# A change to a kernel

A Trainium2 kernel in raw Bass. Each change is traced through the code before it is run; then its result is given, and at the end why.

## The inputs

From the reference program:

~~~python
D_MODEL = 1024
BATCH = 1
SEQ = 256
DEPTH = 1
D_PLE = 256
M_HEADS = 4
M_QK = 128
M_V = 256
M_WIDTH = M_HEADS * M_V
M_CHUNK = 64
CONV_W = 4
A_HEADS = 8
A_DH = 64
A_WIDTH = A_HEADS * A_DH
IDX_HEADS = 8
IDX_DH = 64
TOPK_MAX = 256
Q_BLOCK = 128
REL_BUCKETS = 32
REL_MAX_DIST = 128
D_MIX = M_WIDTH + A_WIDTH
EPS = 1e-6
PROJ_SIZES = [
    M_HEADS * M_QK,
    M_HEADS * M_QK,
    M_WIDTH,
    M_WIDTH,
    M_WIDTH,
    2 * M_HEADS,
    A_WIDTH,
    A_WIDTH,
    A_WIDTH,
    A_WIDTH,
    IDX_HEADS * IDX_DH,
    IDX_DH,
    IDX_HEADS,
]
PROJ_TOTAL = int(sum(PROJ_SIZES))
SPLIT_POINTS = [int(v) for v in np.cumsum(PROJ_SIZES)[:-1]]
DEPTH_2 = 2
N_MIXERS = 4
GATHER_CHUNK = 16
MAX_POS_OFFSET = 4096
MLA_HEADS = 8
MLA_NOPE = 128
MLA_ROPE = 64
MLA_V = 128
MLA_Q_RANK = 256
MLA_KV_RANK = 256
ROPE_BASE = 10000.0
MOBA_HEADS = 8
MOBA_HD = 128
MOBA_BLOCK = 256
MOBA_TOPK = 3
NSA_HEADS = 8
NSA_GROUPS = 2
NSA_HD = 128
NSA_CMP_LEN = 32
NSA_CMP_STRIDE = 16
def setup_inputs(seed=0):
    out = dict(first_inputs(seed))
    for name, value in second_inputs(seed + 1).items():
        if name != "x":
            out[name + "_2"] = value
    return out
def setup_inputs(seed=0):
    import zlib
    import numpy as np
    out = dict(_drawn_inputs(seed))
    spreads = {}
    factors = {'ffn_conv_b_2': 8.0, 'mla_q_norm_2': 8.0, 'mla_kv_norm_2': 8.0}
    for name, (base, spread) in spreads.items():
        noise = np.random.default_rng([zlib.crc32(name.encode()), seed]).standard_normal(out[name].shape)
        drawn = base * np.exp(spread * noise) if base else spread * noise
        out[name] = __import__('jax').numpy.asarray(drawn.astype(out[name].dtype))
    for name, factor in factors.items():
        out[name] = (out[name] * factor).astype(out[name].dtype)
    return out
~~~

## The kernel

This version passes the check below. Parts that the changes do not touch are left out, as marked.

~~~python
import numpy as np
import concourse.bass as bass
from concourse import mybir
from contextlib import ExitStack
BIG = 1e30
COLS = [("norm_in", 8), ("conv_w", 32), ("fconv_w", 132), ("fconv_b", 44), ("q_norm", 2), ("kv_norm", 2),
        ("mod_b", 96), ("c", 8), ("b_gate", 2), ("inv_freq", 1), ("sign", 1), ("nf", 8), ("ln", 64)]
CONSTS = [("ident", 128), ("ones", 256), ("cm", 256), ("cmT", 256)]
def spans(table):
    out, at = {}, 0
    for name, n in table:
        out[name] = (at, at + n)
        at += n
    return out, at
COL_AT, NCOL = spans(COLS)
CONST_AT, NCONST = spans(CONSTS)
LAG = 1
DELAY = 2
P0, P1, P2, P3, P4, P5 = 0, .5, .25, 0, 0, .0
SHARE = 0.5
D1 = 1.05
# ... lines 22 to 27 stand in the diff
        self.sem, self.count, self.items, self.seen = sem, 0, [], {}
    def wait(self, tokens):
        for t in tokens:
            if t is None:
                continue
            if isinstance(t, list):
                self.wait(t)
                continue
            sem, value = t
            if self.seen.get(sem.name, 0) < value:
                self.seen[sem.name] = value
                self.items.append((None, (sem, value), None, None, 0))
    def op(self, tokens, fn, *args, **kw):
        self.wait(tokens)
        self.count += 1
        self.items.append((fn, args, kw, self.sem, 1))
        return self.sem, self.count
    def quiet(self, tokens, fn, *args, **kw):
        self.wait(tokens)
        self.items.append((fn, args, kw, None, 0))
    def dma(self, tokens, sem, value, fn, *args, **kw):
        self.wait(tokens)
        self.items.append((fn, args, kw, sem, 16))
        return sem, value
    def emit(self, eng):
        for fn, args, kw, sem, by in self.items:
            if fn is None:
                eng.wait_ge(*args)
            elif sem is None:
                fn(*args, **kw)
            else:
                fn(*args, **kw).then_inc(sem, by)
# ... lines 60 to 62 left out
        self.ap, self.free = ap, []
# ... lines 64 to 76 left out
        s.free = tokens
        self.spots.insert(0, s)
        return s
    def get(self):
        s = min((x for x in self.spots if x.free is not None), key=lambda x: x.since)
        s.last, s.free = s.free, None
        return s
def build(nc, D, out):
    f32, f32r, i32 = mybir.dt.float32, mybir.dt.float32r, mybir.dt.int32
    ALU, ACT, AX = mybir.AluOpType, mybir.ActivationFunctionType, mybir.AxisListType
    MUL, ADD, SUB, MAX, MIN = ALU.mult, ALU.add, ALU.subtract, ALU.max, ALU.min
    ctx = ExitStack()
    with ctx:
        def sb(name, cols, dt=f32):
            return ctx.enter_context(nc.sbuf_tensor(name, [128, cols], dt))
        def sem(name):
            return ctx.enter_context(nc.semaphore(name))
        P, V, A, G, S = (Queue(sem(n)) for n in ("s_pe", "s_dve", "s_act", "s_pool", "s_sp"))
        ve, ac, po, pe = nc.vector, nc.scalar, nc.gpsimd, nc.tensor
# ... lines 96 to 98 left out
        for i, r_ in enumerate(raw.spots):
            r_.sem, r_.count = sem(f"s_w{i}"), 0
        def more_raw(ap, tokens):
            r_ = raw.add(ap, tokens)
            r_.sem, r_.count = sem(f"s_w{len(raw.spots) - 1}"), 0
        wsp = sb("wsp", NW * 2048, f32r)
        parts_ = Turn([wsp[:, i * 2048:(i + 1) * 2048] for i in range(NW)])
        def load(src, n=1024):
            s = raw.get()
            s.count += 16
            return s, S.dma(s.last, s.sem, s.count, nc.sync.dma_start, s.ap[:, 0:n], src)
        def rows(name, off, n):
            return load(bass.AP(D[name].tensor, off, [[0, 128], [1, n]]), n)
        class Stream:
# ... lines 113 to 115 left out
            def fetch(self):
                name, u, n = self.plan[len(self.ready) + len(self.loads)]
                self.loads.append(load(D[name][u][:, 0:n], n))
            def prepare(self):
# ... lines 120 to 126 left out
                self.ready.append([name, u, w, hi, lo, [th, tr], r, n])
            def low(self):
                name, u, w, hi, lo, toks, r, n = self.ready[self.lows]
                self.turn += self.pool
                if self.turn >= 1:
                    self.turn -= 1
                    tl = G.op(toks, po.tensor_tensor, lo, r.ap[:, 0:n], hi.bitcast(f32), SUB)
# ... lines 134 to 162 left out
            def beside(self, gen, rate):
                t = [gen, rate, 0.0]
                self.tasks.append(t)
                return t
# ... lines 167 to 171 left out
        psum = Turn([ctx.enter_context(nc.psum_tensor(f"ps{i}", [128, 512], f32))[:, :] for i in range(8)])
        cst = sb("cst", NCONST)
        cols = sb("cols", NCOL)
        X = sb("X", 2048)[:, :].rearrange("p (t n) -> p t n", t=2)
# ... lines 176 to 186 left out
        gscr = nc.dram_tensor("gscr", [8, 128, 383], f32, kind="Internal").ap()
# ... lines 188 to 205 left out
        class Parts:
# ... lines 207 to 212 left out
            def part(self, a, b):
# ... lines 214 to 216 left out
        s_in = [sem(f"s_in{i}") for i in range(7)]
        s_rb = sem("s_rb")
        xsrc = D["x"].rearrange("(t p) n -> t p n", t=2)
        t_x = [S.dma([], s_in[2], 16, nc.sync.dma_start, X[:, 0, :], xsrc[0])]
        t_cst = S.dma([], s_in[0], 16, nc.sync.dma_start, cst[:, 0:384], D["consts"][:, 0:384])
        t_x.append(S.dma([], s_in[5], 16, nc.sync.dma_start, X[:, 1, :], xsrc[1]))
        t_cols = S.dma([], s_in[1], 16, nc.sync.dma_start, cols[:, :], D["cols"])
        relb = tiny(8)
# ... lines 225 to 228 left out
        def plan(name, n, cols_=1024):
            units.extend((name, u, cols_) for u in range(n))
# ... lines 231 to 240 left out
        units.extend(("w_out", u, 1024) for u in range(6, 12))
# ... lines 242 to 245 left out
        for g in range(2):
            units.extend([("mla_uk", g, 1024), ("mla_uq", 2 * g, 1024), ("mla_uq", 2 * g + 1, 1024)])
        plan("mla_o", 8)
        for i in range(2):
            if i == 1:
                plan("moba_v", 8)
                for h in range(0, 8, 2):
                    for n_ in ("q", "k"):
                        units.extend((f"moba_{n_}", h + e, 1024) for e in range(2))
                plan("moba_o", 8)
            for u in range(11):
                for n_ in ("a", "b"):
                    units.extend((f"ffn_{n_}{i}", 2 * u + e, 1024) for e in range(2))
                if u:
                    units.extend((f"ffn_o{i}", 2 * u - 2 + e, 1024) for e in range(2))
            units.extend((f"ffn_o{i}", 20 + e, 1024) for e in range(2))
        W = Stream(units)
        for _ in range(3):
            W.fetch()
        t_cst2 = S.dma([], s_in[6], 16, nc.sync.dma_start, cst[:, 384:NCONST], D["consts"][:, 384:NCONST])
        def mm(tokens, o, l, r, start, stop, mark=False, group=True):
            if mark:
                return P.op(tokens, pe.matmul, o, l, r, start=start, stop=stop)
            P.quiet(tokens, pe.matmul, o, l, r, start=start, stop=stop)
        def mm3(tokens, o, l, r, start, stop, mark=False):
            (lh, ll), (rh, rl) = l, r
            mm(tokens, o, lh, rh, start, False)
            mm([], o, lh, rl, False, False)
            return mm([], o, ll, rh, False, stop, mark)
        def proj_b(x, nk, name, first, blocks, evac, outer=False):
            per = 8 // nk
            if outer:
                got = [W.next(name, first + j) for j in range(2)]
                b = psum.get()
# ... lines 280 to 289 left out
            for j in range(2 if outer else 0, blocks):
                if j % per == 0:
                    w, hi, lo, tw = W.next(name, first + j // per)
                if j % 2 == 0:
                    b = psum.get()
# ... lines 295 to 303 left out
        def proj_a(x, nk, name, first, blocks, evac, tail=False, before=None):
            nq = nk // 2
            for cb in range(blocks):
                bs = [psum.get(), psum.get()]
# ... lines 308 to 329 left out
        def split(f, hi, lo, tokens, pool=False):
            t1 = A.op(tokens, ac.copy, hi, f)
            if pool:
                t2 = G.op([t1], po.tensor_tensor, lo, f, hi.bitcast(f32), SUB)
# ... lines 334 to 336 left out
        def transposed(src, deps, dst, nk, scale=None, shift=None, need=None, order=None, apart=False):
# ... lines 338 to 340 left out
            def low_part():
                k, s, t1 = pending.pop(0)
                if k == 4:
                    t2 = G.op([t1], po.tensor_tensor, dst.lo2[k // 2], s.ap, dst.hi2[k // 2].bitcast(f32), SUB)
# ... lines 345 to 349 left out
            if apart:
                for k in range(0, nk, 2):
                    banks[k] = psum.get()
                    for i in range(2):
                        P.quiet([dep(0, k), banks[k].last, t_cst], pe.transpose,
                                banks[k].ap[:, i * 256:i * 256 + 128], src(0, k + i), ID)
            for k in order or range(0, nk, 2):
                b = banks[k] if apart else psum.get()
                for i in range(2):
                    for t in range(1 if apart else 0, 2):
                        o = b.ap[:, i * 256 + t * 128:i * 256 + (t + 1) * 128]
                        if i == 1 and t == 1:
                            last = P.op([dep(t, k), b.last, t_cst], pe.transpose, o, src(t, k + i), ID)
                        else:
                            P.quiet([dep(t, k), b.last, t_cst], pe.transpose, o, src(t, k + i), ID)
                if scale is None:
# ... lines 366 to 368 left out
                elif shift is None:
                    t1 = [A.op([last, need], ac.activation, dst.hi[k + i], b.ap[:, i * 256:(i + 1) * 256],
                               ACT.Copy, scale=scale(k + i)) for i in range(2)]
                    for i in range(2):
                        t2 = V.op([t1, need], ve.scalar_tensor_tensor, dst.lo[k + i], b.ap[:, i * 256:(i + 1) * 256],
                                  scale(k + i), dst.hi[k + i].bitcast(f32), MUL, SUB)
                        dst.dep[k + i] = [t1, t2]
                    b.free = [t2]
                else:
                    s = wk.get()
                    for i in range(2):
                        o, f = s.ap[:, i * 256:(i + 1) * 256], b.ap[:, i * 256:(i + 1) * 256]
                        if k == 6:
                            t1 = A.op([last, s.last, need], ac.activation, o, f, ACT.Identity, bias=shift(k + i),
                                      scale=scale(k + i))
                        else:
                            t1 = V.op([last, s.last, need], ve.tensor_scalar, o, f, scale(k + i), shift(k + i),
# ... lines 386 to 388 left out
                    pending.append((k, s, t1))
# ... lines 390 to 397 left out
        def rsqrt(src, o, n, scale, eps, tokens):
            t = V.op(tokens, ve.tensor_scalar, o, src, scale, eps, MUL, ADD)
            return G.op([t, t_hn], po.tensor_tensor, o, o, half_neg[:, 0:n], ALU.pow)
# ... lines 401 to 404 left out
                return V.op(tokens, ve.tensor_copy, o, i)
            return A.op(tokens, ac.copy, o, i)
        XT = Parts(XTr, 0, 8)
        qkT = grid(take(2048), 8)
        GTf = take(2048)
        GT = grid(GTf, 2)
        aqk = grid(take(2048), 8)
        azT = grid(take(1024), 4)
        iqT = grid(take(1024), 4)
        ikT = take(256)
        mv = take(2 * 4 * 258).rearrange("p (t h n) -> p t h n", t=2, h=4)
        avf = take(1024)
        av = grid(avf, 2)
        scr = take(2816)
        MX = Parts(ra, 0, 12)
        TB = grid(ra[:, 6144:8192], 8)
        sel, onehot = azT[0:4, 0:2, :].rearrange("p k n -> p (k n)"), av[0:32, 0, 0:384]
        ss = tiny(2)
# ... lines 423 to 433 stand in the diff
        S.dma([], s_in[3], 32, nc.sync.dma_start, posi[:, 0:256],
              bass.AP(D["pos_r"].tensor, 0, [[0, 128], [1, 256]]))
        S.dma([], s_in[3], 48, nc.sync.dma_start, posi[:, 256:258], D["pos_c"])
# ... lines 437 to 452 stand in the diff
        ct = V.op([ct], ve.scalar_tensor_tensor, cact, cact, 1.0, cc_, ADD, MUL)
        ct = V.op([ct], ve.tensor_scalar, cact, cact, 0.5, None, MUL)
        t_mod = {}
        MCi = [[tiny(32), tiny(16)], [tiny(32), tiny(16)]]
        r2_used = {}
        ones_r = sb("ones_r", 128, f32r)
        mr = sb("mr", 1024, f32r)
        t_or = A.op([t_cst], ac.copy, ones_r[:, :], ones[:, 0:128])
        def modulation():
            done, mr_free = [], []
            for i in range(2):
                mc, ab = MCi[i]
                for m in range(6):
                    pa = pp_ = None
                    for k in range(8):
                        w, tw = load(D["mod_w"][(i * 6 + m) * 8 + k])
                        if k % 2 == 0:
                            if k == 0:
# ... lines 471 to 475 left out
                        elif k == 1:
                            pp_ = A.op([tw, ct, done], ac.activation, acc[1], w.ap, ACT.Copy, scale=cact[:, k:k + 1])
                            w.free = [pp_]
                        else:
                            t1 = A.op([tw, ct], ac.activation, w.ap, w.ap, ACT.Copy, scale=cact[:, k:k + 1])
                            pp_ = G.op([t1, pp_], po.tensor_tensor, acc[1], acc[1], w.ap, ADD)
                            w.free = [pp_]
                        yield
                    t0 = G.op([pa, pp_], po.tensor_tensor, acc[0], acc[0], acc[1], ADD)
# ... lines 485 to 490 left out
                    if row:
                        br, tb = rows("mod_b", i * 6144 + m * 1024, 1024)
                    for cb in range(2):
# ... lines 494 to 501 left out
                        b = psum.get()
                        if row:
                            mm([t2, t_or, b.last], b.ap, ones_r[:, :], mr[:, 0:512], True, False)
                            last = mm([], b.ap, ones_r[:, :], mr[:, 512:1024], False, True, True)
                            t = V.op([last, tb, r2_used.get(r) if i else None], ve.tensor_tensor, R2[:, r, cs],
                                     b.ap, br.ap[:, cs], ADD)
                        else:
                            for k in range(4):
                                o = b.ap[:, 2 * k:2 * k + 2]
                                mm([t2, t_or, b.last], o, mr[:, k * 128:(k + 1) * 128], ones_r[:, 0:2], True, False)
                                last = mm([], o, mr[:, 512 + k * 128:640 + k * 128], ones_r[:, 0:2], False, True,
# ... lines 513 to 522 left out
                    elif m in (1, 4):
# ... lines 524 to 526 left out
                        if n >= 0:
                            g_, b_ = K("ln", n * 16, 8), K("ln", n * 16 + 8, 8)
                            o_ = ab[:, 0:8] if m == 1 else ab[:, 8:16]
                            t = V.op([t], ve.tensor_tensor, o_, a_, b_, MUL)
                            t = V.op([t], ve.tensor_tensor, s_, s_, o_, ADD)
                        else:
                            g_ = K("nf", 0, 8)
                        t = V.op([t], ve.tensor_tensor, a_, a_, g_, MUL)
                        t_mod[i, m] = [t]
                    yield
        mod = W.beside(modulation(), R[0])
        def until(key):
            while key not in t_mod:
                next(mod[0])
            return t_mod[key]
        d_b1 = {}
        def ev_iq(j, n, b, last):
            if j < 4:
                t = A.op([last], ac.activation, iqT[:, j:j + 2, :], grid(b.ap, 2), ACT.Copy)
                d_b1["iq", j] = d_b1["iq", j + 1] = t
            else:
                t = A.op([last], ac.activation, ikT, b.ap[:, 0:256], ACT.Copy)
# ... lines 549 to 554 stand in the diff
            c = slice(k * 96, (k + 1) * 96)
            last = mm3([tw, XT.dep[k], bw.last], bw.ap[0:96, 0:256], (hi[:, c], lo[:, c]), (XT.hi[k], XT.lo[k]),
                       k == 0, k == 7, k == 7)
        W.done(w, last)
        srow = scr[0:4, 1536:2816]
        ARr, FS, BC, MR, NM = (srow[:, i * 256:(i + 1) * 256] for i in range(5))
        iwT = wk.get()
        iw = tiny(16)
        t_fs = V.op([last, t_cols], ve.tensor_scalar, FS, bw.ap[32:36, 0:256], K("b_gate", 1)[0:4, :], None, ADD)
        t_iT = A.op([t_fs, iwT.last], ac.activation, iwT.ap[64:72, 0:256], bw.ap[64:72, 0:256], ACT.Copy,
                    scale=8.0 ** -0.5)
        t_li = V.op([t_iT], ve.tensor_scalar, ARr, bw.ap[0:4, 0:256], K("b_gate", 0)[0:4, :], None, ADD)
        bw.free = [t_li]
        t_nm, t_ar, t_bm = [], [], []
        def gates():
            t = V.op([t_fs], ve.scalar_tensor_tensor, BC, FS, -1.0, FS, MUL, MAX)
            yield
            t = A.op([t], ac.activation, BC, BC, ACT.Exp, scale=-1.0)
            yield
            t = V.op([t], ve.tensor_scalar, BC, BC, 1.0, None, ADD)
            t2 = V.op([t_fs], ve.tensor_scalar, FS, FS, 0.0, None, MIN)
            yield
            t = A.op([t], ac.activation, BC, BC, ACT.Ln)
            yield
            t = V.op([t, t2], ve.tensor_tensor, FS, FS, BC, SUB)
            t = V.op([t, t_cst], ve.tensor_tensor_scan, BC, ones[0:4, 0:256], FS, 0.0, MUL, ADD)
            yield
            t = V.op([t, t_li], ve.tensor_tensor, ARr, ARr, BC, SUB)
            t_ar.append(t)
            t = V.op([t], ve.tensor_tensor_scan, MR, ARr, ARr, 0.0, MAX, MAX)
# ... lines 585 to 591 stand in the diff
            for t in range(2):
                P.quiet([t_bm, b.last, t_cst], pe.transpose, b.ap[:, t * 4:t * 4 + 4],
                        MR[:, t * 128:(t + 1) * 128], ID[0:4, 0:4])
                last = P.op([t_ar], pe.transpose, b.ap[:, 8 + t * 4:12 + t * 4],
                            ARr[:, t * 128:(t + 1) * 128], ID[0:4, 0:4])
            t_em = A.op([last], ac.activation, em, b.ap[:, 0:8], ACT.Exp, scale=-1.0)
            t_ac = V.op([t_em], ve.tensor_copy, acol, b.ap[:, 8:16])
            b.free = [t_ac]
            return t_em, t_ac
        wsel = [None, None]
        t_sel = [None, None]
        def indexer():
            yield
            b = psum.get()
            for t in range(2):
                last = P.op([t_iT, b.last, t_cst], pe.transpose, b.ap[:, t * 8:t * 8 + 8],
                            iwT.ap[64:72, t * 128:(t + 1) * 128], ID[64:72, 64:72])
            iwT.free = [last]
            t_iw = A.op([last], ac.copy, iw, b.ap[:, 0:16])
            b.free = [t_iw]
            for t in range(2):
                n = 128 * (t + 1)
                sc = [scr[:, (2 * t + q) * 256:(2 * t + q) * 256 + 256] for q in range(2)]
                prev = None
                for hs in ((0, 2), (1, 3), (4, 6), (5, 7)):
                    b = psum.get()
                    for e, h in enumerate(hs):
                        r = slice(64 * (h % 2), 64 * (h % 2) + 64)
                        last = mm([d_b1["iq", h // 2], d_b1["ik"], b.last], b.ap[:, e * n:(e + 1) * n],
                                  iqT[r, h // 2, t * 128:(t + 1) * 128], ikT[r, 0:n], True, True, e == 1)
                    s = wk.get()
                    t1 = A.op([last, s.last], ac.activation, s.ap[:, 0:2 * n], b.ap[:, 0:2 * n], ACT.Relu,
                              scale=0.125)
                    b.free = [t1]
                    for e, h in enumerate(hs):
                        prev = V.op([t1, t_iw, prev, t_cst2, tg], ve.scalar_tensor_tensor, sc[0][:, 0:n],
# ... lines 628 to 639 left out
                t_sel[t] = V.op([t1, t_cst2], ve.tensor_tensor, sc[1][:, 0:n], sc[1][:, 0:n],
# ... lines 641 to 643 left out
        idx = W.beside(indexer(), 1.0)
# ... lines 645 to 651 left out
        def ev_mqk(j, n, b, last):
            fr = []
            s, th = wk.get(), wk.get()
            t0 = [A.op([last, s.last, t_cols], ac.activation, s.ap[:, i * 256:(i + 1) * 256],
                       b.ap[:, i * 256:(i + 1) * 256], ACT.Copy, scale=K("conv_w", 24 + j + i)) for i in range(n)]
            for i in range(n):
                fr.append(conv(s.ap[:, i * 256:(i + 1) * 256], b.ap[:, i * 256:(i + 1) * 256], j + i,
                               t0))
            t = A.op([fr, th.last], ac.activation, th.ap, s.ap, ACT.Tanh, scale=0.5)
# ... lines 661 to 666 left out
        W.pool = P1
        proj_b(XT, 8, "w_mqk", 0, 8, ev_mqk)
        W.pool = P2
        d_mv, d_av, d_g = {}, {}, {}
        t_one = [G.op([], po.memset, mv[:, t, :, 256:257], 1.0) for t in range(2)]
# ... lines 672 to 682 left out
        def mlstm():
            t_em, t_ac = gate_columns()
            yield
            for h in range(4):
                ST = []
                for j in range(2):
                    n = 256 - 128 * j
                    b = psum.get()
                    mm([t_nm, t_misc, b.last], b.ap[:, 0:n], sel[:, h * 128:h * 128 + 128],
                       NM[:, j * 128:256], True, True)
                    last = mm([d_b1["qk", 4 + h], d_b1["qk", h]], b.ap[:, 256:256 + n],
# ... lines 694 to 702 left out
                    ST.append((s, t1))
                    yield
                for t in range(2):
                    b = psum.get()
                    for j in range(t + 1):
                        c = (t - j) * 128
                        last = mm([ST[j][1], d_mv[j, h], t_one, b.last], b.ap[:, 0:257], ST[j][0].ap[:, c:c + 128],
# ... lines 710 to 716 left out
                    t1 = A.op([t1], ac.activation, o, b.ap[:, 0:256], ACT.Copy, scale=rdn[:, i:i + 1])
                    b.free = [t1]
                    s = pt.get()
                    d_h[i] = A.op([t1, s.last], ac.activation, s.ap, o, ACT.Square, accum_out=hss[:, i:i + 1])
# ... lines 721 to 726 left out
        W.finish(gts)
        lstm = W.beside(mlstm(), D1)
        def ev_aqk(j, n, b, last):
            t = A.op([last], ac.activation, aqk[:, j:j + 2, :], grid(b.ap, 2), ACT.Copy,
                     scale=0.125 if j < 4 else 1.0)
# ... lines 732 to 742 left out
        def ev_az(j, n, b, last):
            o = azT[:, j:j + 2, :]
            t = A.op([last], ac.activation, o, grid(b.ap, 2), ACT.Tanh, scale=0.5)
# ... lines 746 to 749 left out
        def attention(score, add_bias, value, dh, finish, may=lambda h: True, lag=3, ahead=None):
            items = [(h, t) for h in range(8) for t in range(2)]
            Ps, PTs, outs = {}, {}, {}
            def first(i):
                h, t = items[i]
                n = 128 * (t + 1)
                b = psum.get()
# ... lines 757 to 761 left out
                t2 = V.op([t1], ve.tensor_reduce, nmx[:, i:i + 1], p, AX.X, MAX, negate=True)
                t3 = A.op([t2], ac.activation, p, p, ACT.Exp, bias=nmx[:, i:i + 1], accum_out=smx[:, i:i + 1])
                Ps[i] = s, t3
            def norm(i):
                s, t3 = Ps[i]
                p = s.ap[:, 0:128 * (items[i][1] + 1)]
                t4 = V.op([t3], ve.reciprocal, smx[:, i:i + 1], smx[:, i:i + 1])
                t5 = V.op([t4], ve.tensor_scalar, p, p, smx[:, i:i + 1], None, MUL)
                Ps[i] = s, t5
            def second(i):
                h, t = items[i]
                s, tk = Ps[i]
                b = psum.get()
# ... lines 775 to 782 left out
            def third(i):
# ... lines 784 to 786 left out
                if t == 0 and h % per == 0:
                    outs["b"] = psum.get()
                b = outs["b"]
                r0 = (h % per) * dh
                for j in range(t + 1):
                    vt, l = value(j, h)
                    last = mm([tk, vt, b.last], b.ap[r0:r0 + dh, t * 128:(t + 1) * 128], l,
# ... lines 794 to 815 left out
        def score1(h, t, n, b):
            r = slice(64 * (h % 2), 64 * (h % 2) + 64)
            return mm([d_b1["aqk", h // 2], d_b1["aqk", 4 + h // 2], b.last], b.ap[:, 0:n],
                      aqk[r, h // 2, t * 128:(t + 1) * 128], aqk[r, 4 + h // 2, 0:n], True, True, True)
        bmt = Turn([scr[:, 1024 + q * 256:1280 + q * 256] for q in range(5)])
# ... lines 821 to 823 left out
        def ahead1(h, t):
            n = 128 * (t + 1)
            s = bmt.get()
            biases.append((s, G.op([t_TB, t_sel[t], s.last], po.tensor_tensor, s.ap[:, 0:n],
                                   TB[:, h, 256 - n:256].bitcast(f32), wsel[t][:, 0:n], ADD)))
# ... lines 829 to 843 left out
        dsa = W.beside(attention(score1, bias1, lambda j, h: (d_av[j], av[:, j, h * 64:(h + 1) * 64]), 64, fin1,
                                 ahead=ahead1), D2)
        def ev_moz(t, cb, b, last):
            c, z = cb // 2, cb % 2
            g = GT[:, t, c * 512:(c + 1) * 512]
            if not z:
                d_g[t, c] = A.op([last, dXT], ac.activation, g, b.ap, ACT.Tanh, scale=0.5)
                return [d_g[t, c]]
            if t == 0:
                mns[c] = rows("m_norm", c * 512, 512)
            mn, tmn = mns[c]
            s = wk.get()
            t1 = A.op([last, s.last], ac.activation, s.ap, b.ap, ACT.Tanh, scale=0.5)
            t2 = V.op([t1], ve.scalar_tensor_tensor, s.ap, s.ap, 1.0, b.ap, ADD, MUL)
            t3 = V.op([t2, d_g[t, c]], ve.scalar_tensor_tensor, g, g, 1.0, s.ap, ADD, MUL)
            s.free = [t3]
            t4 = V.op([t3, tmn], ve.tensor_tensor, g, g, mn.ap[:, 0:512], MUL)
            if t == 1:
                mn.free = [t4]
            d_g[t, c] = t4
# ... lines 864 to 866 left out
        proj_a(XT, 8, "w_moz", 0, 2, ev_moz)
        def gated(c):
            for t in range(2):
                for h in (2 * c, 2 * c + 1):
                    o = hm[:, t * 4 + h, :]
                    d = V.op([t_r, d_g[t, c]], ve.scalar_tensor_tensor, o, o, hss[:, t * 4 + h:t * 4 + h + 1],
                             GT[:, t, h * 256:(h + 1) * 256], MUL, MUL)
                d_hm[t] = d
        def gated_out(c):
            m = MX.part(4 * c, 4 * c + 4)
            m.hi2, m.lo2 = MX.hi2[2 * c:2 * c + 2], MX.lo2[2 * c:2 * c + 2]
            transposed(lambda t, k: hm[:, t * 4 + 2 * c + k // 2, (k % 2) * 128:(k % 2) * 128 + 128], d_hm, m, 4)
            MX.dep[4 * c:4 * c + 4] = m.dep
        d_hm = [None, None]
        gated(0)
        proj_a(XT, 8, "w_moz", 8, 2, lambda t, cb, b, l: ev_moz(t, 2 + cb, b, l),
               before=lambda cb, q: gated_out(0) if (cb, q) == (0, 1) else None)
        gated(1)
# ... lines 885 to 891 stand in the diff
                gated_out(1)
                W.finish(dsa)
            if q == 4:
                d = split(pT.rearrange("p k n -> p (k n)"), PT2.hi2[0], PT2.lo2[0], [t_misc, MX.dep[8:12]])
                PT2.dep = [d, d]
        PT2 = Parts(ra, 6144, 2)
        proj_a(MX, 12, "w_out", 0, 1, ev_wo, False, before_out)
        pl = {}
        PL = aqk.rearrange("p k n -> p (k n)").rearrange("p (t n) -> p t n", t=2)
        ple_end = []
        def ev_ple(t, cb, b, last):
            o = PL[:, t, cb * 512:(cb + 1) * 512]
            t1 = A.op([last, MX.dep[8:12]], ac.copy, o, b.ap)
            pl[t, cb] = t1
            ple_end[:] = [last]
            return [t1]
        proj_a(PT2, 2, "w_ple", 0, 2, ev_ple)
        cosT, sinT, posf = scr[:, 0:256], scr[:, 256:512], scr[:, 512:770]
        dist = grid(scr[:, 770:1282], 2)
        t_tab, t_dist = [], []
        def tables():
            t_pf = V.op([t_misc, MX.dep[8:12]], ve.tensor_copy, posf, posi[:, 0:258])
# ... lines 914 to 921 left out
            for tab, quarter in ((sinT, 0.0), (cosT, 0.25)):
# ... lines 923 to 938 left out
                t_tab.append(t1)
# ... lines 940 to 946 left out
            t_dist.append(t1)
        tbl = W.beside(tables(), 1.0)
        proj_a(MX, 12, "w_out", 6, 1, lambda t, cb, b, l: ev_wo(t, 1, b, l), True)
        transposed(lambda t, k: X[:, t, k * 128:(k + 1) * 128], d_r, XT, 8, apart=True)
# ... lines 951 to 956 left out
        def rms_finish(t):
            t2 = V.op([d_x[t]], ve.tensor_scalar, X[:, t, 0:512], X[:, t, 0:512], fs[:, 2 * t:2 * t + 1], None, MUL)
            t3 = A.op([d_x[t]], ac.activation, X[:, t, 512:1024], X[:, t, 512:1024], ACT.Copy,
                      scale=fs[:, 2 * t:2 * t + 1])
            d_x[t] = {0: t2, 1: t3}
        def ev_gate(t, cb, b, last):
            s = wk.get()
            t1 = A.op([last, s.last], ac.activation, s.ap, b.ap, ACT.Tanh, scale=0.5)
            t2 = V.op([t1, pl[t, cb]], ve.scalar_tensor_tensor, s.ap, s.ap, 1.0, PL[:, t, cb * 512:(cb + 1) * 512],
                      ADD, MUL)
            o = X[:, t, cb * 512:(cb + 1) * 512]
            t3 = V.op([t2, XT.dep], ve.scalar_tensor_tensor, o, s.ap, 0.5, o, MUL, ADD)
            s.free = [t3]
# ... lines 970 to 972 left out
            d_x1[t][cb] = A.op([t3, fq.last], ac.activation, fq.ap, o, ACT.Square,
                               accum_out=fs[:, 2 * t + cb:2 * t + cb + 1])
# ... lines 975 to 984 left out
        W.pool = P3
        ALPHA = 4.0 ** 0.25
        st = tiny(24)
        mv2 = tiny(8)
        def modulated(i, which, deps):
            m = MCi[i][0]
            a, s_ = (8, 0) if which == 0 else (24, 16)
            transposed(lambda t, k: X[:, t, k * 128:(k + 1) * 128], deps, XT, 8,
                       lambda k: m[:, a + k:a + k + 1], lambda k: m[:, s_ + k:s_ + k + 1], [until((i, 1 if which == 0 else 4))], apart=True)
        d_g2 = [None, None]
        def gain(name, off, bias):
            dep = XT.dep
            for n in range(1 + bias):
                g, tg_ = rows(name, off + n * 1024, 1024)
                tg_ = A.op([tg_], ac.activation, g.ap, g.ap, ACT.Copy, scale=ALPHA)
                d_g2[0] = V.op([dep, d_g2[0], tg_], ve.tensor_tensor, X[:, 0, :], X[:, 0, :], g.ap, ADD if n else MUL)
                d_g2[1] = G.op([dep, d_g2[1], tg_], po.tensor_tensor, X[:, 1, :], X[:, 1, :], g.ap, ADD if n else MUL)
                g.free = [d_g2[0], d_g2[1]]
                yield
                yield
        d_z = [None, None]
        later = []
        def resid(r, i, t, cb, b, last):
            W.finish(gn)
            cs = slice(cb * 512, (cb + 1) * 512)
            s = wk.get()
# ... lines 1011 to 1016 stand in the diff
            if cb == 0 and r == 0:
                t2 = V.op([t1, d_g2[t]], ve.tensor_tensor, x, x, s.ap, ADD)
                s.free = [t2]
                V.op([t2], ve.bn_stats, st[:, 2 * t * 6:2 * t * 6 + 6], x)
            elif cb == 0:
                t2 = G.op([t1, d_g2[t]], po.tensor_tensor, x, x, s.ap, ADD)
                later.append((s, t2))
            else:
                t2 = V.op([t1, d_g2[t]], ve.tensor_tensor, x, x, s.ap, ADD)
                s.free = [t2]
                t3 = V.op([t2], ve.bn_stats, st[:, (2 * t + 1) * 6:(2 * t + 1) * 6 + 6], x)
                t2 = t3
                if r:
                    s, t2 = later.pop(0)
                    s.free = [t2]
                    t2 = V.op([t2, t3], ve.bn_stats, st[:, 2 * t * 6:2 * t * 6 + 6], X[:, t, 0:512])
# ... lines 1033 to 1045 stand in the diff
            ln_finish(1)
            return [normed[0], normed[1]]
        gp = Turn([ra[:, q * 1024:(q + 1) * 1024] for q in range(3)])
        def ffn(i):
            outs = [[psum.get() for _ in range(2)] for _ in range(2)]
            held = []
            def second(u, last_one):
                g, dg = held.pop(0)
                W.still = last_one
                if last_one:
                    got = [W.next(f"ffn_o{i}", 2 * u + e) for e in range(2)]
                for t, e in ((0, 0), (0, 1), (1, 0), (1, 1)) if last_one else ((0, 0), (1, 0), (0, 1), (1, 1)):
                    if last_one:
                        w, hi, lo, tw = got[e]
                    elif t == 0:
                        w, hi, lo, tw = W.next(f"ffn_o{i}", 2 * u + e)
                    k0 = u == 0 and e == 0
                    k1 = last_one and e == 1
                    if True:
                        c = slice(e * 256 + t * 128, e * 256 + (t + 1) * 128)
                        cl = slice(512 + e * 256 + t * 128, 512 + e * 256 + (t + 1) * 128)
                        for cb in range(2):
                            cs = slice(cb * 512, (cb + 1) * 512)
                            last = mm3([tw, dg, outs[t][cb].last], outs[t][cb].ap, (g.ap[:, c], g.ap[:, cl]),
                                       (hi[:, cs], lo[:, cs]), k0, k1, k1 or (t == 1 and cb == 1))
                            if k1:
                                outs[t][cb].free = resid(1, i, t, cb, outs[t][cb], last)
                    if t == 1 and not last_one:
                        W.done(w, last)
                if last_one:
                    W.done(got[0][0], last)
                    W.done(got[1][0], last)
# ... lines 1078 to 1083 stand in the diff
                                b.ap[:, q * 256:(q + 1) * 256], ACT.Identity, bias=K("fconv_b", i * 22 + 2 * u + q),
                                scale=K("fconv_w", i * 66 + 44 + 2 * u + q)) for q in range(2)]
                    fr = []
                    for q in range(2):
                        hb = b.ap[:, q * 256:(q + 1) * 256]
                        o = s.ap[:, q * 256:(q + 1) * 256]
                        t1 = t1s
                        for j2 in (1, 0):
                            sh = 2 - j2
                            t1 = V.op([t1], ve.scalar_tensor_tensor, o[:, sh:256], hb[:, 0:256 - sh],
                                      K("fconv_w", i * 66 + 22 * j2 + 2 * u + q), o[:, sh:256], MUL, ADD)
                        fr.append(t1)
                    hold["a"] = s, A.op(fr, ac.activation, s.ap, s.ap, ACT.Gelu_apprx_tanh)
                    return fr
                def evb(j, n, b, last):
                    s, t1 = hold["a"]
                    g = gp.get()
                    t2 = V.op([last, t1], ve.tensor_tensor, s.ap, s.ap, b.ap, MUL)
                    d = split(s.ap, g.ap[:, 0:512], g.ap[:, 512:1024], [t2, g.last], pool=True)
                    s.free = [d[1]]
                    held.append((g, d))
# ... lines 1105 to 1111 left out
        gn = W.beside(gain("norm_final", 0, False), 0.7)
# ... lines 1113 to 1121 left out
        def ev_cq(t, cb, b, last):
            t1 = None
            s = wk.get()
            for c in range(2):
                t1 = A.op([last, s.last], ac.activation, s.ap[:, c * 256:(c + 1) * 256],
                          b.ap[:, c * 256:(c + 1) * 256], ACT.Square,
                          accum_out=cs4[:, 2 * t + c:2 * t + c + 1])
# ... lines 1129 to 1136 left out
        def rope(o, b, last):
# ... lines 1138 to 1140 left out
            t3 = G.op([t1, t2], po.tensor_tensor, o, s.ap[:, 0:256], s.ap[:, 256:512], ADD)
            s.free = [t3]
            return t2, t3
        d_kr = []
        def ev_kr(j, n, b, last):
            t2, t3 = rope(kr, b, last)
            d_kr.append(t3)
# ... lines 1148 to 1159 left out
        proj_a(CT.part(2, 4), 2, "mla_uv", 0, 2, ev_v)
        def ev_q(j, n, b, last):
# ... lines 1162 to 1168 left out
            t2, t3 = rope(qr[:, p, :], b, last)
            d_qr[p] = t3
            return [t2]
        def score2(h, t, n, b):
            r = slice(64 * (h % 2), 64 * (h % 2) + 64)
            mm([d_q[h], d_k[h], b.last], b.ap[:, 0:n], qT[:, h, t * 128:(t + 1) * 128], kT[:, h, 0:n], True, False)
            return mm([d_qr[h // 2], d_kr], b.ap[:, 0:n], qr[r, h // 2, t * 128:(t + 1) * 128], kr[r, 0:n],
# ... lines 1176 to 1186 left out
        for g in range(2):
            proj_b(CT.part(2, 4), 2, "mla_uk", g, 4, lambda j, n, b, l: ev_k(4 * g + j, n, b, l))
            proj_b(CT.part(0, 2), 2, "mla_uq", 2 * g, 8, lambda j, n, b, l: ev_q(8 * g + j, n, b, l))
            if g == 0:
                mt = W.beside(mla, D3)
# ... lines 1192 to 1199 left out
        mla_end = (P.sem, P.count)
        d1 = layer_norm()
        mod[1] = R[4]
        modulated(0, 1, d1)
        W.pool = P4
        gn = W.beside(gain("ln", 0, True), 0.7)
# ... lines 1206 to 1210 left out
        d2 = layer_norm()
        mod[1] = R[5]
        modulated(1, 0, d2)
        W.pool = P5
        gn = W.beside(gain("ln", 2048, True), 0.7)
        def ev_q3(j, n, b, last):
            t1 = A.op([last], ac.activation, qT[:, j:j + 2, :], grid(b.ap, 2), ACT.Copy, scale=128.0 ** -0.5)
            d_q[j] = d_q[j + 1] = t1
            return [t1]
        def score3(h, t, n, b):
            return mm([d_q[h], d_k[h], b.last], b.ap[:, 0:n], qT[:, h, t * 128:(t + 1) * 128], kT[:, h, 0:n],
                      True, True, True)
        def bias3(h, t, n, b, p, toks_):
            return V.op([toks_, t_dist], ve.scalar_tensor_tensor, p, dist[:, t, 0:n], -(2.0 ** -(h + 1)),
                        b.ap[:, 0:n], MUL, ADD)
        proj_a(XT, 8, "moba_v", 0, 2, ev_v)
        extra_end.append(extra.free)
        moba = W.beside(attention(score3, bias3, val2, 128, fin2, lambda h: d_k[h] is not None), D4)
        d_k[0:8] = [None] * 8
        OT.dep[0:8] = [None] * 8
        for h in range(0, 8, 2):
            proj_b(XT, 8, "moba_q", h, 2, lambda j, n, b, l: ev_q3(h + j, n, b, l))
            proj_b(XT, 8, "moba_k", h, 2, lambda j, n, b, l: ev_k(h + j, n, b, l))
        proj_a(OT, 8, "moba_o", 0, 2, lambda t, cb, b, l: resid(0, 1, t, cb, b, l), True,
               with_heads(moba))
        d1 = layer_norm()
        mod[1] = R[6]
        modulated(1, 1, d1)
# ... lines 1239 to 1253 stand in the diff
            S.emit(eng)
        @block.gpsimd
        def _(eng):
            G.emit(eng)
        @block.scalar
        def _(eng):
            A.emit(eng)
        @block.vector
        def _(eng):
            V.emit(eng)
        @block.tensor
        def _(eng):
            P.emit(eng)
def constants():
    c = np.zeros((128, NCONST), np.float32)
    def put(name, a):
        c[:a.shape[0], CONST_AT[name][0]:CONST_AT[name][0] + a.shape[1]] = a
    put("ident", np.eye(128, dtype=np.float32))
# ... lines 1272 to 1297 left out
def layout(I):
# ... lines 1299 to 1306 left out
    o["consts"], o["sel"], o["onehot"] = constants()
# ... lines 1308 to 1324 left out
    put("ln", col(np.stack([a["ln_g_2"], a["ln_b_2"]], 2).reshape(-1)))
# ... lines 1326 to 1328 left out
    cut = np.cumsum([0, 512, 512, 1024, 1024, 1024, 8, 512, 512, 512, 512, 512, 64, 8])
    mq, mk, m_v, mo, mz, mif, aq, ak, a_v, az, iq, ik, iw = (w[:, cut[i]:cut[i + 1]] for i in range(13))
# ... lines 1331 to 1346 left out
    o["ln"] = np.ascontiguousarray(np.stack([a["ln_g_2"], a["ln_b_2"]], 2).reshape(4, 2048))
# ... lines 1348 to 1357 left out
    for g in range(2):
        parts.append(w[:, 4 * g:4 * g + 4, 0:128].reshape(256, 512))
# ... lines 1360 to 1372 left out
def kernel(**inputs):
# ... lines 1374 to 1377 left out
    D = {k[3:]: nc.dram_tensor(k, v.shape, mybir.dt.from_np(v.dtype), kind="ExternalInput").ap()
# ... lines 1379 to 1383 left out
~~~

## The check

Each version is built for the chip and then run in the instruction-level simulator with its race detector on. The run must end, and the outputs must be finite and agree with the reference within bounds. A version can fail by a data race, a semaphore race, a deadlock, NaN or inf, wrong values, a read of memory that it has not written, or a refusal by the build. The simulator fills memory that was never written with NaN and refuses most reads of bytes that still belong to an earlier tile.

## Change 1, to the kernel above

~~~diff
--- before.py
+++ after.py
@@ -22,6 +22,7 @@
 D2 = 1.4
 D3 = 2.0
 D4 = 1.1
+D5 = 0.6
 R = [.85, .85, .85, .85, .85, .85, .85]
 class Queue:
     def __init__(self, sem):
@@ -423,11 +424,11 @@
         Y = GT
         dU = []
         for t in range(2):
-            t1 = V.op([t_x[t]], ve.tensor_tensor, Y[:, t, :], X[:, t, :], X[:, t, :], MUL)
-            t1 = V.op([t1], ve.tensor_reduce, ss[:, t:t + 1], Y[:, t, :], AX.X, ADD) if t == 1 else \
-                A.op([t1], ac.activation, Y[:, t, :], Y[:, t, :], ACT.Copy, accum_out=ss[:, t:t + 1])
+            t1 = A.op([t_x[t]], ac.activation, Y[:, t, :], X[:, t, :], ACT.Square, accum_out=ss[:, t:t + 1])
             t1 = rsqrt(ss[:, t:t + 1], ss[:, t:t + 1], 1, 1.0 / 1024, 1e-6, [t1])
-            dU.append(V.op([t1], ve.tensor_scalar, Y[:, t, :], X[:, t, :], ss[:, t:t + 1], None, MUL))
+            t2 = V.op([t1], ve.tensor_scalar, Y[:, t, 0:512], X[:, t, 0:512], ss[:, t:t + 1], None, MUL)
+            t3 = A.op([t1], ac.activation, Y[:, t, 512:1024], X[:, t, 512:1024], ACT.Copy, scale=ss[:, t:t + 1])
+            dU.append({0: t2, 1: t3})
         transposed(lambda t, k: Y[:, t, k * 128:(k + 1) * 128], dU, XT, 8, lambda k: K("norm_in", k), need=[t_cols],
                    apart=True)
         S.dma([], s_in[3], 16, nc.sync.dma_start, relb[0:32, :], D["rel_bias"])
@@ -437,16 +438,6 @@
         S.dma([], s_in[3], 64, nc.sync.dma_start, onehot, D["onehot"])
         S.dma([], s_in[3], 80, nc.sync.dma_start, sel, D["sel"])
         t_misc = S.dma([], s_in[3], 96, nc.sync.dma_start, pT, D["pT"].rearrange("(k p) n -> p k n", k=2))
-        b = psum.get()
-        last = mm([t_cst, t_cst2, t_misc, b.last], b.ap[0:8, 0:384], relb[0:32, :], onehot, True, True, True)
-        grow = scr[0:8, 0:384]
-        t = V.op([last], ve.tensor_copy, grow, b.ap[0:8, 0:384])
-        b.free = [t]
-        part = grow.ap[0][0]
-        tg = G.dma([t], s_in[4], 16, nc.gpsimd.dma_start, gscr,
-                   bass.AP(grow.tensor, grow.offset, [[part, 8], [0, 128], [1, 383]]))
-        t_TB = G.dma([tg], s_rb, 16, nc.gpsimd.dma_start, TB.bitcast(f32),
-                     bass.AP(gscr.tensor, 127, [[382, 128], [128 * 383, 8], [1, 256]]))
         cact = tiny(8)
         cc_ = K("c", 0, 8)
         ct = A.op([t_cols], ac.activation, cact, cc_, ACT.Tanh, scale=0.5)
@@ -549,6 +540,16 @@
                 d_b1["ik"] = t
             return [t]
         proj_b(XT, 8, "w_iq", 0, 5, ev_iq, True)
+        b = psum.get()
+        last = mm([t_cst, t_cst2, t_misc, b.last], b.ap[0:8, 0:384], relb[0:32, :], onehot, True, True, True)
+        grow = scr[0:8, 0:384]
+        t = V.op([last], ve.tensor_copy, grow, b.ap[0:8, 0:384])
+        b.free = [t]
+        part = grow.ap[0][0]
+        tg = G.dma([t], s_in[4], 16, nc.gpsimd.dma_start, gscr,
+                   bass.AP(grow.tensor, grow.offset, [[part, 8], [0, 128], [1, 383]]))
+        t_TB = G.dma([tg], s_rb, 16, nc.gpsimd.dma_start, TB.bitcast(f32),
+                     bass.AP(gscr.tensor, 127, [[382, 128], [128 * 383, 8], [1, 256]]))
         w, hi, lo, tw = W.next("w_g", 0)
         bw = psum.get()
         for k in range(8):
@@ -585,7 +586,7 @@
             yield
             t_nm.append(V.op([t], ve.tensor_scalar, NM, MR, -1.0, None, MUL))
             t_bm.append(V.op(t_nm, ve.tensor_tensor, MR, MR, BC, ADD))
-        gts = W.beside(gates(), 0.6)
+        gts = W.beside(gates(), D5)
         em, acol = tiny(8), tiny(8)
         def gate_columns():
             b = psum.get()
@@ -885,7 +886,7 @@
         d_r = [{}, {}]
         def ev_wo(t, cb, b, last):
             o = X[:, t, cb * 512:(cb + 1) * 512]
-            d_r[t][cb] = V.op([last, dU], ve.tensor_tensor, o, o, b.ap, ADD)
+            d_r[t][cb] = V.op([last], ve.tensor_tensor, o, o, b.ap, ADD)
             return [d_r[t][cb]]
         def before_out(cb, q):
             if q == 2:
@@ -1011,6 +1012,8 @@
             t1 = V.op([last, until((i, 5 if r else 2)), s.last], ve.tensor_tensor, s.ap, b.ap, R2[:, r, cs], MUL)
             if t == 1 and cb == 1:
                 ln_finish(0)
+                if final:
+                    final_gain(G, po, 0, 512, 1024)
             if i == 0 and t == 1 and cb == 1:
                 r2_used[r] = [t1]
             x = X[:, t, cs]
@@ -1033,13 +1036,25 @@
                 m = mv2[:, t * 4:t * 4 + 4]
                 t1_ = V.op([t2], ve.bn_aggr, m[:, 0:2], st[:, t * 12:(t + 1) * 12].rearrange("p (c s) -> p c s", c=2))
                 d_z[t] = rsqrt(m[:, 1:2], m[:, 2:3], 1, 1.0, 1e-5, [t1_])
+                if t and final:
+                    final_gain(V, ve, 0, 0, 512)
             return [t1]
         normed = {}
-        def ln_finish(t):
+        final = []
+        s_out = sem("s_out")
+        sent = []
+        def final_gain(q, eng, t, c0, c1):
+            (g, tg_), (bb, tb_) = final
+            x = X[:, t, c0:c1]
+            t1 = q.op([normed[t][0], normed[t][1], tg_], eng.tensor_tensor, x, x, g.ap[:, c0:c1], MUL)
+            t1 = q.op([t1, tb_], eng.tensor_tensor, x, x, bb.ap[:, c0:c1], ADD)
+            sent.append(S.dma([t1], s_out, 16 * len(sent) + 16, nc.sync.dma_start,
+                              out[t * 128:(t + 1) * 128, c0:c1], x))
+        def ln_finish(t, cut=512):
             m = mv2[:, t * 4:t * 4 + 4]
             t2 = V.op([d_z[t]], ve.tensor_scalar, m[:, 3:4], m[:, 0:1], m[:, 2:3], -1.0, MUL, MUL)
-            t3 = V.op([t2], ve.tensor_scalar, X[:, t, 0:512], X[:, t, 0:512], m[:, 2:3], m[:, 3:4], MUL, ADD)
-            t4 = A.op([t2], ac.activation, X[:, t, 512:1024], X[:, t, 512:1024], ACT.Identity, bias=m[:, 3:4],
+            t3 = V.op([t2], ve.tensor_scalar, X[:, t, 0:cut], X[:, t, 0:cut], m[:, 2:3], m[:, 3:4], MUL, ADD)
+            t4 = A.op([t2], ac.activation, X[:, t, cut:1024], X[:, t, cut:1024], ACT.Identity, bias=m[:, 3:4],
                       scale=m[:, 2:3])
             normed[t] = {0: t3, 1: t4}
         def layer_norm():
@@ -1078,6 +1093,8 @@
                 g.free = [last]
             for u in range(11):
                 hold = {}
+                if i and u == 8:
+                    final.extend([rows("ln", 6144, 1024), rows("ln", 7168, 1024)])
                 def eva(j, n, b, last):
                     s = wk.get()
                     t1s = [A.op([last, s.last, t_cols], ac.activation, s.ap[:, q * 256:(q + 1) * 256],
@@ -1239,15 +1256,10 @@
         gn = W.beside(gain("ln", 4096, True), 0.7)
         parts_.add(ra[:, 4096:6144], [(P.sem, P.count)])
         ffn(1)
-        d2 = layer_norm()
-        g, tg_ = rows("ln", 6144, 1024)
-        bb, tb_ = rows("ln", 7168, 1024)
-        s_out = sem("s_out")
-        for t in range(2):
-            t1 = V.op([*d2[t].values(), tg_], ve.tensor_tensor, X[:, t, :], X[:, t, :], g.ap, MUL)
-            t1 = V.op([t1, tb_], ve.tensor_tensor, X[:, t, :], X[:, t, :], bb.ap, ADD)
-            S.dma([t1], s_out, 16 * (t + 1), nc.sync.dma_start, out[t * 128:(t + 1) * 128, :], X[:, t, :])
-        S.wait([(s_out, 32)])
+        ln_finish(1, 704)
+        final_gain(G, po, 1, 704, 1024)
+        final_gain(V, ve, 1, 0, 704)
+        S.wait(sent)
         block = ctx.enter_context(nc.Block())
         @block.sync
         def _(eng):
~~~

### Trace

1. The diff in order.
- D5 = 0.6 is added.
- The input norm becomes one ScalarE Square with `accum_out`. Y (in GT) is then scaled in halves by V and A, and `dU` holds dicts.
- The relative-bias block (PSUM bank, `scr[0:8, 0:384]`, `gscr`, TB, `s_in[4]`, `s_rb`) moves after `proj_b(... "w_iq" ...)`.
- `gates()` runs at D5.
- `ev_wo` loses `dU` from its wait.
- `resid` gains two `final_gain` calls.
- `final`, `s_out`, `sent`, `final_gain` and a `cut` argument are added.
- At i = 1, u = 8, two raw slots are loaded with ln rows.
- The tail becomes `ln_finish(1, 704)`, two gains and `S.wait(sent)`.

2. Norm. For t = 0, A waits `t_x[0]`, writes all of `Y[:, 0, :]` and `ss[:, 0:1]`. `rsqrt` runs V after that token and then G `pow`. V writes Y 0:512 and A writes 512:1024, both waiting on the G token. That token follows V, which follows A's Square, so V's overwrite of A's junk output is ordered. A's second write is behind the same wait. Operands are SBUF fp32 with a [128,1] scale, which ScalarE takes. The sum of squares and its 1/1024 scale are unchanged in value.

3. Does `transposed` accept a dict? The lines of `dep` are left out. The same call shape takes `d_r`, a list of dicts with keys 0 and 1 for 512-column halves, so the keying matches. Block k = 0 needs half 0, k = 4 half 1, and k = 6 with i = 1 is columns 896:1024, half 1.

4. Would any remaining direct wait on `dU` break? `Queue.wait` unpacks non-lists as `sem, value`, so a dict would yield keys 0 and 1, and `sem.name` would fail. The only printed direct use was in `ev_wo`, and it is gone. The left-out lines cannot be checked.

5. Is X still safe when `ev_wo` overwrites it? The last readers are V's `t2` on X 0:512 and A's `t3` on X 512:1024. The first `transposed` has P wait dU, A evacuate after P, and V's `scalar_tensor_tensor` wait A's `t1`. ScalarE is strict FIFO and the count is cumulative, so V has passed a value above `t3` long before `ev_wo`, and since P waited dU ahead of A's `t1`, the same wait covers `t2`. Dropping dU loses nothing.

6. Moved block. P waits `t_cst, t_cst2, t_misc, b.last`. relb and onehot are covered by `t_misc` at 96, the total of the six increments on `s_in[3]`. onehot lies in av and sel in azT; their evacuations follow later matmuls on P, which completes in order, so the bytes survive until the read. The V copy writes `scr[0:8, 0:384]`, and srow starts at column 1536, apart from it. The indexer writes `sc[0]` at scr 0:256 with `tg` in its tokens, and it is created after the block, so the name exists. TB is read in `ahead1` behind `t_TB`.

7. Waits that moved with the block: P used to see `t_cst2` and `t_misc` early. Printed code now ahead of it needs ident and ones, held by `t_cst` (columns 0:384), and `t_or` covers ones_r. `proj_b` reads only XT and weights. The names `b`, `t`, `last` are rebound before later use. Every token refers to an earlier item in program order, so the move creates no cycle. D5 equals the old 0.6.

8. `final` in `resid`. It is empty until ffn(1), u = 8, so r = 0 calls and ffn(0) skip it. In the last `second`, resid is called in the order (0,0), (0,1), (1,0), (1,1). At (0,1) `d_z[0]` is set. At (1,1) `ln_finish(0)` sets `normed[0]`, then G gains X[:, 0, 512:1024] after both norm tokens and `tg_`. Its second op waits the first. Later in that call V gains X[:, 0, 0:512]. The popped `bn_stats` there reads X[:, 1, 0:512], a different row block. X row block 0 has no later reader except the output DMA.

9. Tail. `ln_finish(1, 704)`: V writes 0:704, A 704:1024, after `d_z[1]`. G then gains 704:1024 and V gains 0:704, each waiting both tokens. The ranges are disjoint and cover 1024. ln offsets 6144 and 7168 are row 3 of a 4 × 2048 array, as before. G touches SBUF only.

10. Raw slots. Two slots are taken at u = 8 and never freed, so no load reuses them. Would `min` find an empty set? It needs the slot count and the stream's depth, both left out; earlier phases held an `mns` or `br` row beside the stream, and `more_raw` adds slots. This cannot be totalled.

11. Output semaphore. The calls give four DMAs on one `s_out`: `16 * len(sent) + 16` yields 16 (t0, 512:1024), 32 (t0, 0:512), 48 (t1, 704:1024), 64 (t1, 0:704). None waits for the completion of another; each waits only a G or V token. All four may be in flight at once.

12. What does `S.wait(sent)` emit? `wait` walks the list. With seen at 0 it appends wait 16, then 32, 48, 64, because each exceeds the last value seen. The old code emitted a single wait at 32, the total of both DMAs.

13. Who can meet `s_out >= 16`? The Trainium skill ("DMA: Bandwidth & Descriptors") says DMAs finish independently even from one queue, and that two in flight sharing a semaphore can fill each other's count. The wait at 16 can be met by the first DMA's increments or by the fourth's, and likewise at 32 and 48. Only 64 is unambiguous. Data is safe, since 64 follows and nothing reads in between, but the race detector is on.

14. Does the printed code tolerate such a wait elsewhere? `s_in[3]` carries six DMAs and only the 96 token is kept. The two X loads, the two cst loads and each raw slot have their own semaphores. No other printed wait takes a partial total of concurrent DMAs, so the pattern in step 12 is new.

15. Weighing: norm, moved block and gains close by steps 2 to 9. Slot exhaustion is possible but unseen. The fault met first is the partial waits on `s_out`: four unordered completions and waits at 16, 32, 48. On every schedule the values would be right, so the forecast is that the detector reports a semaphore race, with a fair chance that it accepts harmless partial waits.

Verdict before the run: it fails with a semaphore race (chance of passing: 42 in 100).

### Result

The version failed with a semaphore race.

~~~text
SemaphoreRace: SP (I-818) waits for semaphore $121 s_out >= 16, which can be met by SP (I-809) (incremented it to 16) and also by SP (I-815) (incremented it to 64): on hardware the wait may pass after either.
~~~

## Trying a fix

Steps 12 and 13 found this: I-818 is the first wait, `s_out >= 16`, that `S.wait(sent)` emits; I-809 and I-815 are two of the unordered output DMAs, the latter seen reaching 64. The repair is to wait only for the total. No other printed wait takes a partial total.

~~~diff
--- before.py
+++ after.py
@@ -1260,5 +1260,5 @@
         final_gain(G, po, 1, 704, 1024)
         final_gain(V, ve, 1, 0, 704)
-        S.wait(sent)
+        S.wait(sent[-1:])
         block = ctx.enter_context(nc.Block())
         @block.sync
~~~

The last entry of `sent` carries 64, the sum of the four increments of 16, so the only wait left on `s_out` needs every output DMA and no subset can meet it. The slice is still a list of one token, which `wait` accepts. The reported wait stands at the end of the SP queue, so most of the kernel had run by then. What remains is the comparison of values, which steps 2, 8 and 9 support, and a fault in a left-out line. Chance of passing: 93 in 100.

The patched version passed the check.

The pass confirms that the waits below the total were the reported fault, and the output values agree; the patched version was not run on a chip. The patch removes the ambiguous waits but leaves the program doing the same as before, since it still ends at the wait for 64, so it quiets the check. It adds no order and gives up no overlap or part of the change. No other printed place needs mending.

## Why change 1 failed

The rule that decides the case is about increments that a wait for at least a count did not count: such an increment races only when it is ordered neither after the wait nor after the increments that the wait counted. Here SP issues all four output DMAs before the first wait on `s_out`, and none waits for another to complete, so the later ones race with each wait below the total. The DMA page of the Trainium skill gives the ground. Before the change two output DMAs already shared `s_out`, but the tail waited only for their total, 32. A chip would not be harmed: nothing on SP acts between the partial waits, and the wait at 64 guards the end.

The trace in hindsight. The forecast of a semaphore race was right. Steps 11 to 13 decided it, and they hold. Steps 3, 4 and 10 rested on left-out lines: the keying of `dep`, other uses of `dU`, and the raw slot count. The patched version keeps all of that code unchanged and passes, so it settles those doubts for the simulator, as it does for the moved bias block. Step 15's "fair chance that it accepts harmless partial waits" was a guess about the checker, and the message refutes it.

To carry over. When a change collects the tokens of several DMAs that share one semaphore and may be in flight together, list the waits that are actually emitted. While they are all unordered and issued before the waits, only the wait for their full total is unambiguous, and a partial one is reported even when the full one follows at once. A DMA that is ordered after the wait, or after the increments that the wait counts, does not disturb it.
